# FFN down projection: one more k unit moved to the seven-product scheme in the second part's first column pair, with the DRAM store of prepared sums resized

A Trainium2 kernel in Tile, reviewed for correctness before it was run.

## The reference

~~~python
import jax, jax.numpy as jnp
from jax import lax
import numpy as np
D_MODEL = 2048
BATCH = 1
SEQ = 256
DEPTH = 2
N_MIXERS = 2
N_LAYERS_A = (DEPTH + N_MIXERS - 1) // N_MIXERS
N_LAYERS_B = DEPTH // N_MIXERS
CHUNK = 64
EPS = 1e-6
A_HEADS = 8
A_DV = D_MODEL // A_HEADS
A_DK = A_DV // 2
A_QK = A_HEADS * A_DK
A_V = A_HEADS * A_DV
A_IN = 2 * A_QK + 2 * A_V + 4 * A_HEADS
B_EXPAND = 128
B_HEADS = D_MODEL // B_EXPAND
B_DK = B_EXPAND
B_DV = D_MODEL // B_HEADS
B_F = B_HEADS * B_DK
B_V = B_HEADS * B_DV
B_IN = 3 * B_F + 2 * B_V
D_FF = 5504
CONV_W = 3
kernel_name = "hybrid_mlstm_hgrn2_convglu_encoder"
def rmsnorm(x, g):
    xf = x.astype(jnp.float32)
    xf = xf * lax.rsqrt(jnp.mean(xf * xf, axis=-1, keepdims=True) + EPS)
    return xf.astype(x.dtype) * g
def head_rmsnorm(y, g, n_heads):
    b, s, w = y.shape
    yf = y.astype(jnp.float32).reshape(b, s, n_heads, w // n_heads)
    yf = yf * lax.rsqrt(jnp.mean(yf * yf, axis=-1, keepdims=True) + EPS)
    return yf.reshape(b, s, w).astype(y.dtype) * g
def to_chunks(t):
    b, s = t.shape[0], t.shape[1]
    t = t.reshape((b, s // CHUNK, CHUNK) + t.shape[2:])
    perm = (1, 0, 3, 2) + tuple(range(4, t.ndim))
    return t.transpose(perm)
def from_chunks(t):
    nc, b, h, l, d = t.shape
    return t.transpose(1, 0, 3, 2, 4).reshape(b, nc * l, h, d)
def _mlstm_chunk(carry, xs):
    c_st, n_st, m_st = carry
    q, k, v, ig, lf = xs
    L = q.shape[2]
    b = jnp.cumsum(lf, axis=-1)
    g_tot = b[..., -1]
    lower = jnp.tril(jnp.ones((L, L), dtype=bool))
    d = jnp.where(lower, b[..., :, None] - b[..., None, :] + ig[..., None, :], -jnp.inf)
    m_inter = b + m_st[..., None]
    m_t = jnp.maximum(jnp.max(d, axis=-1), m_inter)
    s = jnp.einsum('bhtk,bhsk->bhts', q, k) * jnp.exp(d - m_t[..., None])
    w_inter = jnp.exp(m_inter - m_t)
    num = jnp.einsum('bhts,bhsv->bhtv', s, v) + w_inter[..., None] * jnp.einsum('bhtk,bhvk->bhtv', q, c_st)
    den = jnp.sum(s, axis=-1) + w_inter * jnp.einsum('bhtk,bhk->bht', q, n_st)
    h = num / jnp.maximum(jnp.abs(den), jnp.exp(-m_t))[..., None]
    a = g_tot[..., None] - b + ig
    m_new = jnp.maximum(g_tot + m_st, jnp.max(a, axis=-1))
    w_s = jnp.exp(a - m_new[..., None])
    decay = jnp.exp(g_tot + m_st - m_new)
    c_st = decay[..., None, None] * c_st + jnp.einsum('bhs,bhsv,bhsk->bhvk', w_s, v, k)
    n_st = decay[..., None] * n_st + jnp.einsum('bhs,bhsk->bhk', w_s, k)
    return (c_st, n_st, m_new), h
def mlstm_direction(q, k, v, ig, lf):
    b, _, h, dk = q.shape
    dv = v.shape[-1]
    init = (jnp.zeros((b, h, dv, dk), jnp.float32), jnp.zeros((b, h, dk), jnp.float32),
            jnp.zeros((b, h), jnp.float32))
    xs = (to_chunks(q), to_chunks(k), to_chunks(v), to_chunks(ig), to_chunks(lf))
    _, out = lax.scan(_mlstm_chunk, init, xs)
    return from_chunks(out)
def mlstm_mixer(hn, w_in, b_gate, head_g, w_out):
    b, s, _ = hn.shape
    p = hn @ w_in
    q, k, v, o, gates = jnp.split(p, [A_QK, 2 * A_QK, 2 * A_QK + A_V, 2 * A_QK + 2 * A_V], axis=-1)
    gates = (gates + b_gate).astype(jnp.float32).reshape(b, s, 4, A_HEADS)
    ig_f, lf_f = gates[:, :, 0], jax.nn.log_sigmoid(gates[:, :, 1])
    ig_b, lf_b = gates[:, :, 2], jax.nn.log_sigmoid(gates[:, :, 3])
    q = q.astype(jnp.float32).reshape(b, s, A_HEADS, A_DK) * (A_DK ** -0.5)
    k = k.astype(jnp.float32).reshape(b, s, A_HEADS, A_DK)
    v = v.astype(jnp.float32).reshape(b, s, A_HEADS, A_DV)
    fl = lambda t: jnp.flip(t, axis=1)
    y = mlstm_direction(q, k, v, ig_f, lf_f) + fl(mlstm_direction(fl(q), fl(k), fl(v), fl(ig_b), fl(lf_b)))
    y = y.reshape(b, s, A_V).astype(hn.dtype)
    y = head_rmsnorm(y, head_g, A_HEADS) * jax.nn.sigmoid(o)
    return y @ w_out
def _hgrn_chunk(s_st, xs):
    q, k, lf, v = xs
    L = q.shape[2]
    b = jnp.cumsum(lf, axis=2)
    lower = jnp.tril(jnp.ones((L, L), dtype=bool))
    rel = jnp.where(lower[:, :, None], b[:, :, :, None, :] - b[:, :, None, :, :], -jnp.inf)
    attn = jnp.einsum('bhtsk,bhsk->bhts', jnp.exp(rel) * q[:, :, :, None, :], k)
    o = jnp.einsum('bhts,bhsv->bhtv', attn, v) + jnp.einsum('bhtk,bhkv->bhtv', q * jnp.exp(b), s_st)
    b_end = b[:, :, -1]
    s_st = jnp.exp(b_end)[..., None] * s_st + jnp.einsum('bhsk,bhsv->bhkv', k * jnp.exp(b_end[:, :, None] - b), v)
    return s_st, o
def hgrn_direction(q, k, lf, v):
    b, _, h, dk = q.shape
    dv = v.shape[-1]
    init = jnp.zeros((b, h, dk, dv), jnp.float32)
    _, out = lax.scan(_hgrn_chunk, init, (to_chunks(q), to_chunks(k), to_chunks(lf), to_chunks(v)))
    return from_chunks(out)
def hgrn_mixer(hn, w_in, lb, head_g, w_out):
    b, s, _ = hn.shape
    p = hn @ w_in
    q, i, g, f_f, f_b = jnp.split(p, [B_F, B_F + B_V, B_F + 2 * B_V, 2 * B_F + 2 * B_V], axis=-1)
    log_lb, log_1mlb = jnp.log(lb), jnp.log1p(-lb)
    def gate(f):
        f = f.astype(jnp.float32)
        log_f = jnp.logaddexp(log_lb, log_1mlb + jax.nn.log_sigmoid(f))
        k = (1.0 - lb) * jax.nn.sigmoid(-f)
        return (k.reshape(b, s, B_HEADS, B_DK), log_f.reshape(b, s, B_HEADS, B_DK))
    k_f, lf_f = gate(f_f)
    k_b, lf_b = gate(f_b)
    q = q.astype(jnp.float32).reshape(b, s, B_HEADS, B_DK)
    v = i.astype(jnp.float32).reshape(b, s, B_HEADS, B_DV)
    fl = lambda t: jnp.flip(t, axis=1)
    y = hgrn_direction(q, k_f, lf_f, v) + fl(hgrn_direction(fl(q), fl(k_b), fl(lf_b), fl(v)))
    y = y.reshape(b, s, B_V).astype(hn.dtype)
    y = head_rmsnorm(y, head_g, B_HEADS) * jax.nn.silu(g)
    return y @ w_out
def conv_glu(hn, w_up, conv_w, conv_b, w_down):
    u = hn @ w_up
    a, v = jnp.split(u, 2, axis=-1)
    s = a.shape[1]
    pad = CONV_W // 2
    ap = jnp.pad(a, ((0, 0), (pad, pad), (0, 0)))
    c = conv_b
    for j in range(CONV_W):
        c = c + ap[:, j:j + s] * conv_w[j]
    return (jax.nn.gelu(c, approximate=False) * v) @ w_down
def setup_inputs(seed: int = 0) -> dict:
    key = jax.random.key(seed)
    ks = jax.random.split(key, 20)
    f32 = jnp.float32
    nrm = lambda k, shape, scale: jax.random.normal(k, shape, f32) * scale
    i_bias = -3.0 + 0.1 * jax.random.normal(ks[0], (N_LAYERS_A, 2, A_HEADS), f32)
    f_bias = jnp.linspace(3.0, 6.0, A_HEADS, dtype=f32) + 0.1 * jax.random.normal(ks[1], (N_LAYERS_A, 2, A_HEADS), f32)
    b_gate = jnp.stack([i_bias[:, 0], f_bias[:, 0], i_bias[:, 1], f_bias[:, 1]], axis=1).reshape(N_LAYERS_A, 4 * A_HEADS)
    return {
        "x": jax.random.normal(ks[2], (BATCH, SEQ, D_MODEL), f32),
        "norm_mix_g": 1.0 + nrm(ks[3], (DEPTH, D_MODEL), 0.02),
        "norm_ffn_g": 1.0 + nrm(ks[4], (DEPTH, D_MODEL), 0.02),
        "mlstm_w_in": nrm(ks[5], (N_LAYERS_A, D_MODEL, A_IN), D_MODEL ** -0.5),
        "mlstm_b_gate": b_gate,
        "mlstm_head_g": 1.0 + nrm(ks[6], (N_LAYERS_A, A_V), 0.02),
        "mlstm_w_out": nrm(ks[7], (N_LAYERS_A, A_V, D_MODEL), A_V ** -0.5),
        "hgrn_w_in": nrm(ks[8], (N_LAYERS_B, D_MODEL, B_IN), D_MODEL ** -0.5),
        "hgrn_lb": nrm(ks[9], (DEPTH, B_F), 0.5),
        "hgrn_head_g": 1.0 + nrm(ks[10], (N_LAYERS_B, B_V), 0.02),
        "hgrn_w_out": nrm(ks[11], (N_LAYERS_B, B_V, D_MODEL), B_V ** -0.5),
        "ffn_w_up": nrm(ks[12], (DEPTH, D_MODEL, 2 * D_FF), D_MODEL ** -0.5),
        "ffn_conv_w": nrm(ks[13], (DEPTH, CONV_W, D_FF), CONV_W ** -0.5),
        "ffn_conv_b": nrm(ks[14], (DEPTH, D_FF), 0.02),
        "ffn_w_down": nrm(ks[15], (DEPTH, D_FF, D_MODEL), D_FF ** -0.5),
        "final_g": 1.0 + nrm(ks[16], (D_MODEL,), 0.02),
    }
def reference(x, norm_mix_g, norm_ffn_g, mlstm_w_in, mlstm_b_gate, mlstm_head_g, mlstm_w_out,
              hgrn_w_in, hgrn_lb, hgrn_head_g, hgrn_w_out, ffn_w_up, ffn_conv_w, ffn_conv_b,
              ffn_w_down, final_g):
    sm = jax.nn.softmax(hgrn_lb.astype(jnp.float32), axis=0)
    lower_bounds = jnp.cumsum(sm, axis=0) - sm[0]
    h = x
    for layer in range(DEPTH):
        j = layer // N_MIXERS
        hn = rmsnorm(h, norm_mix_g[layer])
        if layer % N_MIXERS == 0:
            mix = mlstm_mixer(hn, mlstm_w_in[j], mlstm_b_gate[j], mlstm_head_g[j], mlstm_w_out[j])
        else:
            mix = hgrn_mixer(hn, hgrn_w_in[j], lower_bounds[layer], hgrn_head_g[j], hgrn_w_out[j])
        h = h + mix
        h = h + conv_glu(rmsnorm(h, norm_ffn_g[layer]), ffn_w_up[layer], ffn_conv_w[layer],
                         ffn_conv_b[layer], ffn_w_down[layer])
    return rmsnorm(h, final_g)
_drawn_inputs = setup_inputs
def setup_inputs(seed=0):
    import zlib
    import numpy as np
    out = dict(_drawn_inputs(seed))
    spreads = {}
    factors = {'mlstm_head_g': 3.77,
     'hgrn_head_g': 21.318,
     'ffn_conv_b': 3.556,
     'final_g': 8.444,
     'norm_ffn_g': 3.522}
    for name, (base, spread) in spreads.items():
        noise = np.random.default_rng([zlib.crc32(name.encode()), seed]).standard_normal(out[name].shape)
        drawn = base * np.exp(spread * noise) if base else spread * noise
        out[name] = __import__('jax').numpy.asarray(drawn.astype(out[name].dtype))
    for name, factor in factors.items():
        out[name] = (out[name] * factor).astype(out[name].dtype)
    return out
~~~

## The kernel before

This version passed the check below.

Parts that the change does not touch are left out, as marked.

~~~python
from contextlib import ExitStack
import numpy as np
import concourse.bass as bass
import concourse.tile as tile
from concourse import mybir
F32 = mybir.dt.float32
F32R = mybir.dt.float32r
I32 = mybir.dt.int32
AF = mybir.ActivationFunctionType
ALU = mybir.AluOpType
PSUM = bass.MemoryType.PSUM
P = 128
T = 256
D = 2048
KT = D // P
FT = 5504 // P
FA = 22
FB = FT - FA
AH = 8
BH = 16
EPS = 1e-6
QSCALE = 128 ** -0.5
BIG = 1.0e4
NEG = -3.0e38
_COLS = [
    ("mix_g", 2 * KT), ("ffn_g", 2 * KT), ("a_head_g", KT), ("b_head_g", KT),
    ("lb", 2 * KT), ("b_gate", 1), ("conv_b", 2 * FT), ("conv_w", 2 * 3 * FT),
]
OFF, _n = {}, 0
for _name, _w in _COLS:
    OFF[_name] = _n
    _n += _w
NPP = _n
STEP = 1.9
SPREAD = 2.4
LOOK = 3
RAW = 3
WB = 4
MORE = 2
MIX = 5
LEAD = 48
TEMP = 3
GATES = 4 * AH
SEVEN = (0, 1, 2, 3, 4, 5, 6, 7, 8), (0, 1, 2, 3, 4, 5, 6, 7)
FLY = 4
EARLY = 16.0
STORED = 2 * (len(SEVEN[0]) + len(SEVEN[1]) - 2)
BY_TRANSFERS = (6, 25.0), (14, 29.5)
FIRST = 12, 8
START = 26.0, 62.0
SCRATCH = 4096
SEVEN_MIX = (2, 4, 6)
QUAD = 32
LEVELS = (1, 2, 4, 8, 16, 32, 64)
FINE = 5
C_ID, C_LV = 0, 128
NKEPT = C_LV + FINE * QUAD
C_MF, C_MB, C_SUM = 0, 256, 512
NCST = NKEPT + C_SUM + 128
def trunk_kernel(ctx, tc, xT, x_d, fg_d, pp_d, cst_d, w_gate, w_first, w_aq, w_ak, w_av, w_ao, w_aout, w_ao2,
                 w_bq, w_bv, w_bg, w_bout, w_bo2, w_up, w_d0, w_d1, out, mscr, tscr):
    nc = tc.nc
    act, dve, pool, pe = nc.scalar, nc.vector, nc.gpsimd, nc.tensor
    keep = ctx.enter_context(tc.tile_pool(name="keep", bufs=1))
    wpool = ctx.enter_context(tc.tile_pool(name="wpool", bufs=1))
    ev = ctx.enter_context(tc.tile_pool(name="ev", bufs=1))
    psm = ctx.enter_context(tc.tile_pool(name="psm", bufs=4, space=PSUM))
    psa = ctx.enter_context(tc.tile_pool(name="psa", bufs=4, space=PSUM))
    pp = keep.tile([P, NPP], F32, name="pp")
    cst = keep.tile([P, NKEPT], F32, name="cst")
    ones = keep.tile([P, T], F32, name="ones")
    pad = keep.tile([P, 8], F32, name="pad")
    hmx = keep.tile([P, 2], F32, name="mhalf")
    hm = keep.tile([P, 2, D], F32, name="hm")
    ident = cst[:, C_ID:C_ID + P]
    def col(name, i):
        o = OFF[name] + i
        return pp[:, o:o + 1]
    def aux(name):
        return psa.tile([P, 512], F32, tag="aux", name=name)
    class Side:
        def __init__(self):
            self.now, self.jobs, self.behind = 0.0, [], []
        def push(self, gen, behind=False):
            (self.behind if behind else self.jobs).append([gen, self.now])
        def step(self, job):
            try:
                job[1] = self.now + (next(job[0]) or STEP)
            except StopIteration:
                (self.jobs if job in self.jobs else self.behind).remove(job)
        def tick(self, dt):
            self.now += dt
            for job in self.jobs + self.behind:
                if job[1] <= self.now:
                    self.step(job)
        def until(self, ready, behind=False):
            while not ready():
                them = self.jobs + self.behind if behind else list(self.jobs)
                assert them
                for job in them:
                    self.step(job)
        def drain(self):
            self.until(lambda: not self.jobs)
    side, held = Side(), []
    class Chunk:
        def __init__(self, kind, src, nk, x, done, before=None, swap=(), first=False, paced=False, hold=False):
            self.swap, self.first, self.paced, self.hold = swap, first, paced, hold
            self.kind, self.src, self.nk, self.x, self.done, self.before = kind, src, nk, x, done, before
            self.width = {"fm": 256, "tm": 512, "st": 512}[kind]
    pin = tc.keep_in_program_order
    turns = dict(w=0)
    def load_raw(src, b0, b1, start=nc.sync.dma_start):
        raw = wpool.tile([P, 2048], F32, tag="raw", bufs=RAW, name="raw")
        start(raw[:, :b1 - b0], src[:, b0:b1])
        return raw
    def split_weights(chunks):
        def parts(r, m, pin=lambda ins: ins, more=None):
            where, bufs = wpool, WB
            if more is not None:
                turns["w"] += 1
                if turns["w"] % 3 == 0:
                    where, bufs = more, MORE
            wh, wl = (where.tile([P, 1024], F32R, tag=n, bufs=bufs, name=n) for n in ("wh", "wl"))
# ... lines 124 to 135 left out
        for ch in chunks[1:]:
# ... lines 137 to 140 left out
            for b0 in range(0, total, 2048):
                b1 = min(total, b0 + 2048)
                raw = loaded.pop(0) if loaded else load_raw(ch.src, b0, b1, late if ch.paced else nc.sync.dma_start)
                for c0 in range(0, b1 - b0, 1024):
                    m = min(1024, b1 - b0 - c0)
                    at = b0 + c0 if ch is chunks[1] else total
                    if at == 0:
                        first.gate()
                    if at < LOOK * 1024:
                        wh, wl = parts(raw[:, c0:c0 + m], m, pin)
                    elif ch is chunks[2] and b0 == c0 == 0:
                        wh, wl = parts(raw[:, c0:c0 + m], m, first.behind_v)
                    else:
                        wh, wl = parts(raw[:, c0:c0 + m], m)
                    if at == (LOOK - 1) * 1024:
                        first.sums()
                    yield wh, wl, m // ch.width
    def temporary(pool_, name):
        return pool_.tile([P, 1536], F32, tag="avc", bufs=TEMP, name=name)
    def split_squares(ch, parts):
        units, raws, kept = (ch.nk + 1) // 2, {}, {}
        side.until(lambda: not ch.waits, True)
        def raw(u):
            if u not in raws and u < units:
                n = 1536 if u in ch.stored else min(2048, 1024 * ch.nk - 2048 * u)
                go = nc.sync.dma_start if ch.own is None else late
                raws[u] = load_raw(ch.src, 2048 * u, 2048 * u + n, go)
                if u in ch.stored:
                    go(raws[u][:, 1536:2048], ch.stored[u][:, 1536:2048])
                    if ch.own and u == 0:
                        kept[u] = [ch.pool.tile([P, 1024], F32, tag=n, bufs=MORE, name="T")[:, 0:m] for n, m in (("wh", 1024), ("wl", 512))]
                        go(kept[u][0], ch.stored[u][:, 0:1024])
                        go(kept[u][1], ch.stored[u][:, 1024:1536])
                    else:
                        T = temporary(ch.pool, "T")
# ... lines 176 to 185 left out
        for u in range(units):
            r = raw(u)
            yield *parts(r[:, 0:1024], 1024, more=ch.pool), 1
            if u + 1 in ch.seven and u + 1 not in ch.stored:
                combine(u + 1)
            if u in ch.seven:
                yield *parts(kept[u][0], 1024, more=ch.pool), 1
            if 2 * u + 1 < ch.nk:
                yield *parts(r[:, 1024:2048], 1024, more=ch.pool), 1
            if u in ch.seven:
                yield *parts(kept[u][1], 512, more=ch.pool), 1
    def banks():
        return [psm.tile([P, 512], F32, tag="mm", name="mm") for _ in range(2)]
    def squares_by_seven(ch, fetch, ready):
# ... lines 200 to 202 left out
        held.append(ch)
        def product(ps, x, w, stop, pin=lambda ins: ins):
            (xh, xl), (wh, wl) = x, w
            for i, (a, b) in enumerate(((xh, wh), (xh, wl), (xl, wh))):
                pin(pe.matmul(ps, a, b, start=id(ps) not in begun, stop=stop and i == 2))
                begun.add(id(ps))
        def half(x, t):
            return x[:, t * P:(t + 1) * P], x[:, T + t * P:T + (t + 1) * P]
        def block(p, i):
            return tuple(w[:, i * 512:(i + 1) * 512] for w in p)
        units, last = (ch.nk + 1) // 2, max(ch.seven)
        def tail(u):
            for _ in range(3):
# ... lines 216 to 223 left out
        for u in range(units):
            if ch.bank and u == units - 2:
                tail(u)
                held.pop()
# ... lines 228 to 239 left out
            def products(*them):
                for ps, x, w in them:
                    product(ps, x, w, u == last and ps in psm_)
                    side.tick(0.65)
            def piece():
# ... lines 245 to 247 left out
            B11, B22 = block(p[:2], 0), block(p[:2], 1)
            if u in ch.seven:
                S1, S3, S2, S4 = ch.sums(u)
                products((P1, A11, B11), (C12, S4, B22))
# ... lines 252 to 268 left out
    def stream(chunks):
# ... lines 270 to 277 left out
        for ch in chunks:
# ... lines 279 to 285 left out
            while k < ch.nk:
                fetch()
                wh, wl, n = ready.pop(0)
                if ch.kind == "fm":
                    ops = [(kk, f, part) for kk in range(n) for f in range(2) for part in "hl"]
                    for i in ch.swap:
                        i -= 2 * k
                        if 0 <= i < 2 * n - 1:
                            ops[2 * i + 1:2 * i + 3] = ops[2 * i + 2], ops[2 * i + 1]
                    hold = pin if ch.hold and k == 0 else lambda ins: ins
                    for kk, f, part in ops:
                        x = ch.x(k + kk)
                        c = kk * ch.width + f * P
                        if part == "h":
                            hold(pe.matmul(ps[f], wh[:, c:c + P], x, start=k + kk == 0, stop=False))
                            continue
# ... lines 302 to 306 left out
                for kk in range(n):
# ... lines 308 to 310 left out
                    ops = [(t, i) for t in range(2) for i in range(3)]
                    if ch.first and st:
                        ops.sort(key=lambda o: (0, 2, 1)[o[1]])
                    for t, i in ops:
                        a, w = ((0, wh), (0, wl), (T, wh))[i]
                        pe.matmul(ps[t], x[:, a + t * P:a + (t + 1) * P], w[:, c], start=st and i == 0, stop=sp and i == 2)
                    side.tick(1.3)
                    k += 1
            ch.done(ps)
    def split(dst, src, gcol, pin=lambda ins: ins):
        pin(act.activation(dst[:, 0:T], src, AF.Copy, scale=gcol))
        pin(dve.scalar_tensor_tensor(dst[:, T:2 * T], src, gcol, dst[:, 0:T].bitcast(F32), ALU.mult, ALU.subtract))
    def fm_sum(mp, ps, dst):
        b = mp.tile([P, T], F32, tag="b", bufs=3, name="b")
        act.copy(b, ps[:, T:2 * T])
        dve.tensor_tensor(dst, ps[:, 0:T], b, ALU.add)
    def fm_scaled(mp, ps, R, dst, scale=None):
# ... lines 328 to 330 left out
        else:
            dve.scalar_tensor_tensor(dst, dst, scale, R, ALU.mult, ALU.mult)
    def late(dst, src):
        tc.keep_in_program_order(nc.sync.dma_start(dst, src))
    class Norm:
        def __init__(self, gname, goff):
            self.g, self.o = gname, goff
            self.xs, self.rc_, self.R_ = [None] * KT, None, None
        def take(self, k, src, g=None, *pin):
            self.xs[k] = keep.tile([P, 2 * T], F32R, tag=f"xt{k}", name=f"xt{k}")
            split(self.xs[k], src, col(self.g, self.o + k) if g is None else g, *pin)
        def squares(self, c, pin=lambda ins: ins):
            if c == 0:
                self.ss = ev.tile([P, 2, 4], F32, tag="ss8", bufs=2, name="ss8")
            cs = slice(512 * c, 512 * c + 512)
            for t in range(2):
                square(hm[:, t, cs], self.ss[:, t, c:c + 1], pin)
        def total(self, pin=lambda ins: ins):
            ss = self.ss
            pin(dve.tensor_tensor(ss[:, :, 0:2], ss[:, :, 0:2], ss[:, :, 2:4], ALU.add))
# ... lines 351 to 354 left out
        def turn(self, c):
# ... lines 356 to 361 left out
            if c == 3:
                self.total()
                self.finish()
                self.spread()
        def two(self, k0, pz, pin=lambda ins: ins):
            for k in (k0, k0 + 1):
                for t in range(2):
# ... lines 369 to 372 left out
        def bank(self, ps, i):
# ... lines 374 to 380 left out
            for k0 in ((0, 2), (8, 10), (4, 6))[i]:
                self.two(k0, psm.tile([P, 512], F32, tag="mm", name="mm"), pin)
        def finish(self):
            sums = [self.ss[:, t, 0:1] for t in range(2)]
            rc = ev.tile([P, 2], F32, tag="rc", bufs=2, name="rc")
# ... lines 386 to 389 left out
        def spread(self):
            dg = ev.tile([P, T], F32, tag="dg", bufs=1, name="dg")
# ... lines 392 to 396 left out
            self.R_ = ev.tile([P, T], F32, tag="R", bufs=2, name="R")
            act.copy(self.R_, pr[:, 0:T])
        @property
        def R(self):
            side.until(lambda: self.R_ is not None)
            return self.R_
        @property
        def rc(self):
            side.until(lambda: self.rc_ is not None)
            return self.rc_
        def x(self, k):
            side.until(lambda: self.xs[k] is not None)
            return self.xs[k]
    class FinalNorm:
        def begin(self, mp):
            small = mp.tile([P, 64], F32, name="fss")
            self.ss = small[:, 0:8].rearrange("p (a b) -> p a b", a=2)
            self.rc = small[:, 8:10]
        def load(self):
            self.g = [keep.tile([P, 512], F32, tag=f"xt{c}", name=f"fg{c}") for c in range(4)]
# ... lines 417 to 437 left out
        def bank(self, ps, i):
# ... lines 439 to 443 left out
            if c == 2:
                sq = keep.tile([P, 512], F32, tag=f"xt{6 + t}", name="sq")
# ... lines 446 to 450 left out
            last = keep.tile([P, 512], F32, tag=f"xt{4 + t}", name="fl")
# ... lines 452 to 469 left out
    def square(src, total, pin=lambda ins: ins):
        jk = ev.tile([P, 512], F32, tag="jk", bufs=1, name="jk")
        pin(act.activation(jk, src, AF.Square, accum_out=total))
    def head_scale(ss, width):
        rs = ev.tile([P, 2], F32, tag="rs", bufs=6, name="rs")
# ... lines 475 to 486 left out
    def slot(j, name, more=None):
        where = keep if j < KT else more
        return where.tile([P, 2 * T], F32R, tag=f"yt{j}", name=f"{name}{j}")
    def token_sums(mp, i, a, b, S, last=None):
        m = 384 if last else 512
        sx = mp.tile([P, 2 * m], F32R, tag=f"sx{i}", name="sx")
# ... lines 493 to 501 left out
    def pair(src, nk, c0, x, sums, norm, seven):
        def part(t, c):
            o = 512 * (c0 + c)
            return hm[:, t, o:o + 512]
        def mid(ps):
            P1, P6, P7, P5 = ps
            u = ev.tile([P, 512], F32, tag="jk", bufs=1, name="u")
            act.copy(u, P1)
            dve.tensor_tensor(part(0, 0), part(0, 0), P1, ALU.add)
            dve.tensor_tensor(u, u, P6, ALU.add)
            dve.tensor_tensor(part(0, 1), part(0, 1), P5, ALU.add)
            dve.tensor_tensor(part(0, 1), part(0, 1), u, ALU.subtract)
            dve.tensor_tensor(part(1, 1), part(1, 1), P5, ALU.add)
            dve.tensor_tensor(u, u, P7, ALU.subtract)
            pool.tensor_tensor(part(1, 0), part(1, 0), u, ALU.add)
            pool.tensor_tensor(part(1, 1), part(1, 1), u, ALU.subtract)
        def done(ps):
            for i in (0, 2, 1, 3):
                h = part(i // 2, i % 2)
                dve.tensor_tensor(h, h, ps[i], ALU.add)
            if norm is not None:
                add(c0)
                side.push(second())
        def add(c):
            (norm.squares if ch.later else norm.add)(c)
        def second():
            yield 3.0
            add(c0 + 1)
        ch = Chunk("st", src, nk, x, done)
        ch.mid, ch.seven, ch.sums = mid, seven, sums
        ch.stored, ch.waits, ch.pool, ch.bank, ch.later, ch.own = {}, None, None, None, False, None
        return ch
    def prepare_by_transfers(todo, period):
        def unit(src, dst, left):
            late(dst, src)
            T2, T3, T4, T1 = (dst[:, j * 512:(j + 1) * 512] for j in range(4))
            B11, B12 = src[:, 0:512], src[:, 1536:2048]
            yield 12.0
            for out, in_ in ((T3, B12), (T1, B11), (T2, T3), (T4, T2)):
# ... lines 541 to 549 left out
    def prepare(mp, todo, start, period):
        loaded = []
        def load(i):
            if i < len(todo):
                n = ("wh", "wl")[i % 2]
                r = [mp.tile([P, 1024], F32, tag=n, bufs=MORE, name=f"p{n}") for _ in range(2)]
# ... lines 556 to 574 left out
    def mixed(at, w, w2, x, norm, close):
        c0, _, _, c3 = project(lambda c: w[c // 3], KT, x, norm)
        op, SX, first = ExitStack(), {}, c0.done
        def sums(u):
            side.until(lambda: u in SX)
            return SX[u]
        two, todo = pair(w2, KT, 1, x, sums, norm, SEVEN_MIX), []
        two.waits = []
        for i, u in enumerate(SEVEN_MIX):
            two.stored[u] = tscr[2 * STORED + at + i]
            two.waits.append(True)
            todo.append((w2[:, 2048 * u:2048 * (u + 1)], two.stored[u], two.waits))
        def token():
            for i, u in enumerate(SEVEN_MIX):
                f = temporary(two.pool, "f")
                for j in range(2):
                    y = x(2 * u + j).bitcast(F32)
                    dve.tensor_tensor(f[:, j * T:(j + 1) * T], y[:, 0:T], y[:, T:2 * T], ALU.add)
                SX[u] = token_sums(two.pool, i, f[:, 0:T], f[:, T:2 * T], f[:, 2 * T:4 * T])
                yield 5.0
        def done(ps):
            side.drain()
            close()
            two.pool = op.enter_context(tc.tile_pool(name="op", bufs=1))
            two.pool.tile([P, LEAD], F32, name="lead")
            first(ps)
            side.push(token())
        c0.done, c3.before = done, op.close
        return [c0, two, c3], todo
    def mlstm(norm, nxt):
        YT = [None] * KT
        H = 64
        stack, startup = ExitStack(), ExitStack()
        sp = startup.enter_context(tc.tile_pool(name="sp", bufs=1))
        gx = sp.tile([P, KT + KT * T], F32, name="gx")
        wg = sp.tile([P, KT * GATES], F32, name="wg")
# ... lines 611 to 613 left out
        def load(loaded, follower):
            raws = [keep.tile([P, 512], F32, tag=f"yt{k}", name=f"raw{k}") for k in range(KT)]
# ... lines 616 to 628 left out
            for b in (0, 2048):
                r = wpool.tile([P, 2048], F32, tag="raw", bufs=RAW, name="raw")
                loaded.append(r)
                for c in (0, 1024):
                    late(r[:, c:c + 1024], follower.src[:, b + c:b + c + 1024])
            for c in range(2):
                for t in range(2):
# ... lines 636 to 643 left out
        def begin():
            c = stack.enter_context(tc.tile_pool(name="cols", bufs=1))
            box["cc"] = c.tile([P, 2, H], F32, name="cc")
            box["emn"] = c.tile([P, 2, H], F32, name="emn")
            masks = box["masks"] = c.tile([P, NCST - NKEPT], F32, name="masks")
# ... lines 649 to 655 left out
            mp = box["mp"] = stack.enter_context(tc.tile_pool(name="ml", bufs=1))
            box["V"] = [mp.tile([P, 2, 2, 258], F32R, name=name) for name in ("Vh", "Vl")]
# ... lines 658 to 660 left out
        def gates(gs):
            with tc.tile_pool(name="gt", bufs=1) as gp:
                R = norm.R
                gz = gp.tile([P, T], F32, name="gz")
# ... lines 665 to 668 left out
                xf = gp.tile([H, T], F32, tag="xf", name="xf")
                e = gp.tile([H, T], F32, name="e")
                u = gp.tile([H, T], F32, tag="u", name="u")
                l = gp.tile([H, T], F32, tag="l", name="l")
                lf = gp.tile([H, T], F32, name="lf")
# ... lines 674 to 683 left out
                B = gp.tile([H, T], F32, tag="l", name="B")
# ... lines 685 to 691 left out
                C = gp.tile([H, T + 2], F32, name="C")
                M = gp.tile([H, T + 2], F32, tag="u", name="M")
                m = gp.tile([H, T], F32, tag="xf", name="m")
# ... lines 695 to 709 left out
        def two_parts(ps, name, scale=None):
            z = box["mp"].tile([P, T], F32, tag="qk", bufs=2, name="qk")
            zs = box["mp"].tile([P, 2 * T], F32R, tag=name, bufs=2, name=name)
# ... lines 713 to 716 left out
        def weights(hd):
            mp, cc = box["mp"], box["cc"]
            Mb = mp.tile([P, 2, T], F32, tag="Mb", bufs=2, name="Mb")
# ... lines 720 to 722 left out
            W = mp.tile([P, 768], F32, tag="W", bufs=2, name="W")
# ... lines 724 to 728 left out
        def head(st, j):
# ... lines 730 to 732 left out
            S = aux("S")
# ... lines 734 to 738 left out
            Wh = mp.tile([P, 768], F32R, tag="Wh", bufs=2, name="Wh")
            Wl = mp.tile([P, 768], F32R, tag="Wl", bufs=2, name="Wl")
# ... lines 741 to 743 left out
            y = mp.tile([P, 2, T], F32, tag="y", bufs=2, name="y")
            for t, dr, terms in ((0, 0, ((0, 0),)), (0, 1, ((384, 0), (512, 1))),
# ... lines 746 to 748 left out
                for i, (w, v) in enumerate(parts):
                    pe.matmul(pn[:, 0:258], w, v, start=(i == 0), stop=(i == len(parts) - 1))
                rd = mp.tile([P, 1], F32, tag="rd", bufs=4, name="rd")
                act.activation(rd, pn[:, 256:257], AF.Abs)
# ... lines 753 to 759 left out
            ss = mp.tile([P, 2], F32, tag="ss", bufs=2, name="ss")
            for t in range(2):
                jk = ev.tile([P, 512], F32, tag="jk", bufs=1, name="jk")
# ... lines 763 to 783 left out
        for pr in range(AH // 2):
            st = dict(pr=pr, y=[None, None], W=[None, None])
            def done_v(ps, pin=lambda ins: ins, st=st):
                Vh, Vl = box["V"]
                for t in range(2):
# ... lines 789 to 801 left out
            def done_o(ps, st=st):
                sg = box["mp"].tile([P, 2, 512], F32, tag="sg", bufs=1, name="sg")
# ... lines 804 to 813 left out
            def done_first(ps, done_v=done_v):
# ... lines 815 to 818 left out
                gs = ev.tile([P, T], F32, tag="gs", name="gs")
# ... lines 820 to 829 left out
            def behind_v(ins):
                tc.add_manual_dep(ins.ins, last[ins.ins.engine],
# ... lines 832 to 847 left out
        def yx(k):
            side.until(lambda: YT[k] is not None)
            return YT[k]
        them, todo = mixed(0, w_aout, w_ao2, yx, nxt, stack.close)
        return chunks + them, todo
    def hgrn(norm, nxt):
        YT = [None] * KT
        stack = ExitStack()
        box = {}
        def begin():
            mp = box["mp"] = stack.enter_context(tc.tile_pool(name="hg", bufs=1))
            box["turn"] = 0
            lb = box["lb"] = mp.tile([P, KT], F32, name="lb")
            oml = box["oml"] = mp.tile([P, KT], F32, name="oml")
            t0 = mp.tile([P, 2, KT], F32, name="t0")
            t1 = mp.tile([P, KT], F32, name="t1")
# ... lines 864 to 881 left out
        def take(hd, what, ps):
            mp = box["mp"]
            st = heads[hd]
            if what == 0:
                st["q"] = mp.tile([P, T], F32, tag="q", bufs=2, name="q")
                fm_scaled(mp, ps, norm.R, st["q"], box["oml"][:, hd:hd + 1])
                st["QK"] = mp.tile([P, 1152], F32, tag="QK", bufs=2, name="QK")
                st["G"] = mp.tile([P, 768], F32, tag="G0", bufs=2, name="G")
# ... lines 890 to 892 left out
            QZ, KZ, G = st["QK"][:, 0:512], st["QK"][:, 512:1024], st["G"]
            z = mp.tile([P, T], F32, tag="z", bufs=2, name="z")
# ... lines 895 to 903 left out
            else:
                st["ks"] = mp.tile([P, T], F32, tag="ks", bufs=2, name="ks")
                pool.tensor_tensor(st["ks"], KZ[:, 0:T], KZ[:, T:2 * T], ALU.add)
                side.push(head(hd))
        def head(hd):
            mp = box["mp"]
            st = heads[hd]
            while hd and "done" not in heads[hd - 1]:
                yield 0.3
            QZ, KZ = st["QK"][:, 0:640], st["QK"][:, 512:1152]
            q, ks, G = st["q"], st["ks"], st["G"]
            AT = mp.tile([P, 4, P], F32, tag="AT", bufs=2, name="AT")
            AD = mp.tile([P, 2, QUAD], F32, tag="AD", bufs=2, name="AD")
            def gather(h):
                i = box["turn"] % (4 + MIX)
                box["turn"] += 1
                if i < 4:
                    m = keep.tile([P, 2, T], F32, tag=f"yt{KT - 4 + i}", name=f"kq{i}")
                else:
                    m = mp.tile([P, 2, T], F32, tag="kq", bufs=MIX, name="kq")
# ... lines 924 to 938 left out
            for li, h in enumerate(LEVELS):
# ... lines 940 to 942 left out
                if h < 64:
                    ms.append(gather(2 * h))
                    n //= 2
                    G2 = mp.tile([P, 3 * n], F32, tag=f"G{h}", bufs=2, name="G2")
                    pool.tensor_tensor(G2, G[:, 0:6 * n:2], G[:, 1:6 * n:2], ALU.mult)
                    G = G2
# ... lines 949 to 953 left out
            pe.matmul(pa[:, 3 * P:4 * P], KZ[:, T + P:2 * T], QZ[:, 0:P], start=True, stop=True)
            product(pa[:, 0:T], *ms[6], 64, lambda b: (b // 2 ^ 1) * 64)
            product(pa[:, 0:T], *ms[5], QUAD, lambda b: (b ^ 1) * QUAD)
            product(pa[:, 0:T], ks, q, QUAD, lambda b: b * QUAD)
            for i in reversed(range(FINE)):
                product(pd[:, i * 64:(i + 1) * 64], *ms[i], QUAD, lambda b: b * QUAD)
            for j in range(4):
                o = slice(j * QUAD, (j + 1) * QUAD)
# ... lines 962 to 973 left out
            y = mp.tile([P, T], F32, tag="y", bufs=4, name="y")
            ss = mp.tile([P, 2], F32, tag="ss", bufs=2, name="ss")
# ... lines 976 to 980 left out
            for t in range(2):
                jk = ev.tile([P, 512], F32, tag="jk", bufs=1, name="jk")
# ... lines 983 to 1004 left out
        for qd in range(BH // 4):
            four = dict()
            def done_v(ps, four=four):
                four["V"] = box["mp"].tile([P, 2, 512], F32, tag="V", bufs=1, name="V")
                for t in range(2):
                    act.activation(four["V"][:, t], ps[t], AF.Copy, scale=norm.rc[:, t:t + 1])
            def done_g(ps, four=four, qd=qd):
                sg = four["sg"] = box["mp"].tile([P, 2, 512], F32, tag="sg", bufs=1, name="sg")
                for t in range(2):
                    act.activation(sg[:, t], ps[t], AF.Sigmoid, scale=norm.rc[:, t:t + 1])
                    dve.scalar_tensor_tensor(sg[:, t], ps[t], norm.rc[:, t:t + 1], sg[:, t], ALU.mult, ALU.mult)
                side.push(finish(qd, four))
            for i in range(6):
                if i == 3:
                    chunks.append(Chunk("tm", w_bv[qd], KT, norm.x, done_v))
                def done_i(ps, i=i, qd=qd):
                    for f in range(2):
                        r = 2 * i + f
                        take(4 * qd + r // 3, r % 3, ps[f])
                chunks.append(Chunk("fm", w_bq[6 * qd + i], KT, norm.x, done_i, begin if not chunks else None,
                                    swap=swaps.get((qd, i), (1, 13) if i == 3 else ())))
            for j in range(4):
                heads[4 * qd + j]["qd"] = four
            chunks.append(Chunk("tm", w_bg[qd], KT, norm.x, done_g))
        def yx(k):
            side.until(lambda: YT[k] is not None)
            return YT[k]
        them, todo = mixed(len(SEVEN_MIX), w_bout, w_bo2, yx, nxt, stack.close)
        return chunks + them, todo
    def ffn(layer, norm, nxt):
        stack = ExitStack()
        box = dict(n=STORED * layer)
        chunks, pairs, todo = [], [], []
        def begin():
            box["mp"] = stack.enter_context(tc.tile_pool(name="ff", bufs=1))
            box["mp"].tile([P, LEAD], F32, name="lead")
            for ch in pairs:
                ch.pool = box["mp"]
            if isinstance(nxt, FinalNorm):
                nxt.begin(box["mp"])
        def done_up(f, i, GT, SX, seven):
            def go(ps):
                mp, R = box["mp"], norm.R
                avc = temporary(mp, "avc")
                a, v, c = (avc[:, j * T:(j + 1) * T] for j in range(3))
                for z, p in ((a, ps[0]), (v, ps[1])):
                    act.copy(z, p[:, T:2 * T])
                    dve.tensor_tensor(z, p[:, 0:T], z, ALU.add)
                av = avc[:, 0:2 * T].rearrange("p (a b) -> p a b", a=2)
                dve.tensor_tensor(av, av, R.unsqueeze(1).broadcast_to([P, 2, T]), ALU.mult)
                cw = [col("conv_w", (layer * 3 + w) * FT + f) for w in range(3)]
                act.activation(c, a, AF.Identity, bias=col("conv_b", layer * FT + f), scale=cw[1])
                dve.scalar_tensor_tensor(c[:, 1:T], a[:, 0:T - 1], cw[0], c[:, 1:T], ALU.mult, ALU.add)
                dve.scalar_tensor_tensor(c[:, 0:T - 1], a[:, 1:T], cw[2], c[:, 0:T - 1], ALU.mult, ALU.add)
                act.activation(c, c, AF.Gelu)
                dve.tensor_tensor(c, c, v, ALU.mult)
                g = slot(i, "g", mp)
                act.copy(g[:, 0:T], c)
                dve.tensor_tensor(g[:, T:2 * T], c, g[:, 0:T].bitcast(F32), ALU.subtract)
                GT.append(g)
                if i % 2 and i // 2 in seven:
                    n = seven.index(i // 2)
                    z = GT[i - 1][:, P:T], GT[i - 1][:, T + P:2 * T]
                    SX[i // 2] = token_sums(mp, n, box["c"], c, avc[:, 0:2 * T], z)
                box["c"] = c
            return go
        for part, (f0, nf) in enumerate(((0, FA), (FA, FB))):
            GT, SX, seven = [], {}, SEVEN[part]
            def prep(part=part, nf=nf):
                if part == 0:
                    begin()
                n = BY_TRANSFERS[layer][0]
                jobs = todo[n:n + FIRST[layer]] if part == 0 else todo[n + FIRST[layer]:]
                start = 18.0 if part else START[layer]
                side.push(prepare(box["mp"], jobs, start, (nf * 10.4 - start - EARLY) / (len(jobs) + 0.2)), True)
            for i in range(nf):
                chunks.append(Chunk("fm", w_up[layer, f0 + i], KT, norm.x, done_up(f0 + i, i, GT, SX, seven),
                                    prep if i == 0 else None,
                                    swap=(0, 2) if part and i == 0 else (3,) if f0 + i == 1 else (), paced=True,
                                    hold=part == 1 and i == 0))
            for c0, src in ((0, w_d0[layer][:, f0 * 1024:(f0 + nf) * 1024]), (2, w_d1[layer][:, f0 * 1024:(f0 + nf) * 1024])):
                ch = pair(src, nf, c0, lambda k, GT=GT: GT[k], lambda u, SX=SX: SX[u], nxt if part else None, seven)
                ch.waits, ch.own = [], c0 == 0
                for u in seven:
                    if u != FLY:
                        ch.stored[u] = tscr[box["n"]]
                        ch.waits.append(True)
                        todo.append((src[:, 2048 * u:2048 * (u + 1)], tscr[box["n"]], ch.waits))
                        box["n"] += 1
                pairs.append(ch)
                chunks.append(ch)
            if part and isinstance(nxt, FinalNorm):
                pairs[-2].before = nxt.load
                pairs[-1].bank, pairs[-1].order = nxt.bank, range(4)
            elif part:
                pairs[-2].later = True
                pairs[-1].bank, pairs[-1].order = nxt.bank, (0, 2, 1, 3)
        def sums_ahead(mine):
            n, period = BY_TRANSFERS[layer]
            side.push(prepare_by_transfers(mine + todo[:n], period), True)
        return chunks, stack.close, sums_ahead
    pool.memset(ones, 1.0)
    pool.memset(hmx, -0.5)
    pool.memset(pad, 0.0)
    pool.memset(pad[:, 0:4:2], 1.0)
    idle = aux("idle")
    for i in range(90):
        o = i % 4 * QUAD
        pe.matmul(idle[o:o + QUAD, 0:53], ones[:, 0:QUAD], ones[:, 0:53], start=True, stop=True)
    n0, n1, n2, n3 = Norm("mix_g", 0), Norm("ffn_g", 0), Norm("mix_g", KT), Norm("ffn_g", KT)
    nf = FinalNorm()
    chunks, mine = mlstm(n0, n1)
    c, close0, ahead0 = ffn(0, n1, n2)
    chunks[6].before = lambda: ahead0(mine)
    chunks += c
    c, other = hgrn(n2, n3)
    b = c[0].before
    def swap():
        close0()
        b()
    c[0].before = swap
    d, close1, ahead1 = ffn(1, n3, nf)
    c[1].before = lambda: ahead1(other)
    chunks += c + d
    stream(chunks)
    close1()
def _cols(w, width):
    K, N = w.shape
    v = w.reshape(K // P, P, N // width, width).transpose(2, 1, 0, 3)
    return np.ascontiguousarray(v).reshape(N // width, P, (K // P) * width)
def _pcol(v):
    return np.asarray(v).reshape(-1, P).T
def _constants():
    c = np.zeros((P, NCST), np.float32)
    s, t = np.arange(P)[:, None], np.arange(P)[None, :]
    c[:, C_ID:C_ID + P] = s == t
    for i, r in enumerate((0, 64, 32, 96)):
        for h in range(AH):
            c[i * AH + h:P:4 * AH, NKEPT + C_SUM + r + h] = 1.0
    c[:, NKEPT + C_MF:NKEPT + C_MF + P] = np.where(s > t, BIG, 0.0)
    c[:, NKEPT + C_MB + P:NKEPT + C_MB + 2 * P] = np.where(s < t, BIG, 0.0)
    for i, h in enumerate(LEVELS[:FINE]):
        same = (s // (2 * h) == t // (2 * h)) & (s // h != t // h)
        c[:, C_LV + i * QUAD:C_LV + (i + 1) * QUAD] = same[:QUAD, :QUAD][np.arange(P) % QUAD]
    return c
def layout(x, norm_mix_g, norm_ffn_g, mlstm_w_in, mlstm_b_gate, mlstm_head_g, mlstm_w_out, hgrn_w_in, hgrn_lb,
           hgrn_head_g, hgrn_w_out, ffn_w_up, ffn_conv_w, ffn_conv_b, ffn_w_down, final_g):
    A = np.asarray
    wa, wb = A(mlstm_w_in)[0], A(hgrn_w_in)[0]
    bg = np.zeros((P, 1), np.float32)
    for i, r in enumerate((0, 64, 32, 96)):
        bg[r:r + AH, 0] = A(mlstm_b_gate)[0, i * AH:(i + 1) * AH]
    down = A(ffn_w_down).reshape(2, FT, P, 4, 512)
    def squares(v):
        m = len(v) // 2
        w = v[:2 * m].reshape(m, 2, P, 2, 512)
        w = np.stack([w[:, 0, :, 0], w[:, 1, :, 1], w[:, 1, :, 0], w[:, 0, :, 1]], axis=2)
        w = w.transpose(1, 0, 2, 3).reshape(P, m * 2048)
        return np.ascontiguousarray(np.concatenate([w, v[2 * m:].transpose(1, 0, 2, 3).reshape(P, -1)], axis=1))
# ... lines 1164 to 1188 left out
def build(nc, ins, out_shape=(2, P, D), **kw):
    ap = {k: nc.dram_tensor("in_" + k, a.shape, mybir.dt.from_np(a.dtype), kind="ExternalInput").ap()
          for k, a in ins.items()}
    out = nc.dram_tensor("out", out_shape, F32, kind="ExternalOutput").ap()
    mscr = nc.dram_tensor("mscr", (64, T), F32, kind="Internal").ap()
    tscr = nc.dram_tensor("tscr", (2 * (STORED + len(SEVEN_MIX)), P, 2048), F32, kind="Internal").ap()
# ... lines 1195 to 1210 left out
~~~

## The change

The down projection multiplies 2x2 blocks with seven products instead of eight for the k units listed in `SEVEN`. The change adds unit 8 to the second part of each layer, but only for the first column pair. The second pair keeps eight units, because its last units are handed over to the norm that follows. One more set of weight sums per layer is prepared and kept in `tscr`, so `STORED` grows from 30 to 31, and the tensor engine saves one product group per layer.

~~~diff
--- before.py
+++ after.py
@@ -40,12 +40,12 @@
 MIX = 5
 LEAD = 48
 TEMP = 3
 GATES = 4 * AH
-SEVEN = (0, 1, 2, 3, 4, 5, 6, 7, 8), (0, 1, 2, 3, 4, 5, 6, 7)
+SEVEN = (0, 1, 2, 3, 4, 5, 6, 7, 8), (0, 1, 2, 3, 4, 5, 6, 7, 8)
 FLY = 4
 EARLY = 16.0
-STORED = 2 * (len(SEVEN[0]) + len(SEVEN[1]) - 2)
+STORED = 2 * (len(SEVEN[0]) + len(SEVEN[1]) - 2) - 1
 BY_TRANSFERS = (6, 25.0), (14, 29.5)
 FIRST = 12, 8
 START = 26.0, 62.0
 SCRATCH = 4096
@@ -1082,11 +1082,11 @@
                                     prep if i == 0 else None,
                                     swap=(0, 2) if part and i == 0 else (3,) if f0 + i == 1 else (), paced=True,
                                     hold=part == 1 and i == 0))
             for c0, src in ((0, w_d0[layer][:, f0 * 1024:(f0 + nf) * 1024]), (2, w_d1[layer][:, f0 * 1024:(f0 + nf) * 1024])):
-                ch = pair(src, nf, c0, lambda k, GT=GT: GT[k], lambda u, SX=SX: SX[u], nxt if part else None, seven)
+                ch = pair(src, nf, c0, lambda k, GT=GT: GT[k], lambda u, SX=SX: SX[u], nxt if part else None, seven[:8] if part and c0 else seven)
                 ch.waits, ch.own = [], c0 == 0
-                for u in seven:
+                for u in ch.seven:
                     if u != FLY:
                         ch.stored[u] = tscr[box["n"]]
                         ch.waits.append(True)
                         todo.append((src[:, 2048 * u:2048 * (u + 1)], tscr[box["n"]], ch.waits))
~~~

## The check

The check is the build for the chip, then a run in the instruction-level simulator with its race detector on. The run must end, and the outputs must be finite and agree with the reference within bounds. The ways it can end:

A. it passes
B. a data race: two accesses to the same memory (SBUF, PSUM or DRAM) that nothing orders, a PSUM bank conflict among them
C. a semaphore race: a wait that different increments can meet, or an increment or clear that is not ordered with a wait and can change what the wait sees
D. deadlock or hang: instructions wait on each other for ever, whether the build finds the cycle, the simulator stops, or the run times out
E. NaN or inf turns up in an output or on the way
F. wrong values: finite, but they differ from the reference by more than the check allows
G. a read of memory that was never written or still holds another tile's data, or an access out of bounds
H. the build refuses the kernel: no space, an operand or instruction that the hardware rules do not allow, or a check of the builder such as low-precision accumulation
I. the chip stops the program with an error

## The review, before the run

**DRAM slots for prepared sums.** Each layer fills `tscr[box["n"]]` from `STORED * layer`. Part 0 stores 8 units (nine less `FLY`) for each of two pairs, 16 in all. Part 1 now stores 8 for `c0 == 0` and 7 for `c0 == 2`. The total is 31, and `2 * (9 + 9 - 2) - 1` is 31. Layer 1 uses 31..61 and `mixed` uses `2 * STORED + at + i`, which is 62..67. The tensor has `2 * (31 + 3)` = 68 entries, so nothing overlaps or runs out.

**Units and shapes.** Part 1 has `nk` = 21, so there are 11 units and the last is a half. Unit 8 covers columns 16384..18432 of 21504. It is a full pair in `squares`, where `m` = 21. `for u in ch.seven` now agrees with what each pair consumes: the second pair neither stores nor waits for unit 8.

**Token sums.** `done_up` gets the full nine-entry `seven`. At i = 17 it writes `SX[8]` with n = 8, which is the tag `sx8`. Part 0 already uses that tag at the same width, so no space is added. The old `sx8` is last read by part 0's second pair, and Tile orders the new first write behind that release. The second pair leaves `SX[8]` unread, which is harmless.

**PSUM groups.** `last = max(ch.seven)` becomes 8 for the first pair. That pair has no `bank`, so the branch `if ch.bank and u == units - 2` is not taken. Part 0 already runs 11 units with last = 8. The second pair still has last = 7 and its tail at unit 9. The `stop` flags and `mid` follow `last`.

**Rotation of weight slots.** `turns["w"] % 3` decides which `wh`/`wl` tiles come from the two-slot pool. The first pair of part 1 now makes 9·4 + 2 + 1 = 39 calls instead of 37, so later phases move.
- Pairs with `own` true, which also put `kept[0]` in that pool, start at phases 1, 0, 2, 1. Before they started at 1, 0, 0, 2, so every phase had already run.
- Second pairs start at 2, 0, 0, 1, against 2, 1, 1, 0 before. These too are known phases.
- The hgrn `mixed` pair moves from phase 2 to phase 1, which is new. Its loads use plain `nc.sync.dma_start`, with no pinned order and no `kept` tiles under the `wh`/`wl` tags, so a cycle is hard to form.

**Pacing of `prepare`: least trust.** Jobs in part 1 go from 12 to 13 in layer 0 and from 8 to 9 in layer 1. The layer 0 period falls from 184.4/12.2 = 15.1 to 184.4/13.2 = 14.0. The nominal end is 18 + 13.2·13.97 ≈ 202.4, as before. The down weights start about 8 to 10 units before 218.4, so the slack is nearly unchanged.

Each job takes both slots of one tag. If a job were still open when `kept[0]` or a pinned `late` load is traced, a store pinned behind that load could close a cycle. `side.until(lambda: not ch.waits, True)` waits only for the pair's own jobs. The body of `prepare` is not shown, so this is closed only by the margin `EARLY`. The odd job count makes the last job use `wh` instead of `wl`, but `kept[0]` needs one slot of each tag either way.

**Ordering of stores and reads.** The new unit uses the same `late` DMAs, tracked tiles and `waits` entries as the other units. The Trainium skill's page "DMA: Bandwidth & Descriptors" says that two DMAs on one queue are not ordered by the queue. The order therefore comes from Tile's dependencies, as in the version that passed.

**Numerics.** One more unit out of eleven, on one column pair, uses sums and differences in the same split form. The extra rounding is small beside what the other units already contribute. No new dtype or operand rule appears.

**Slices at the tail.** `n = 1536 if u in ch.stored` is valid for unit 8, and unit 10 still loads 1024 columns.

Chances: A 82%, B 2%, C 1%, D 8%, E 1%, F 2%, G 2%, H 2%, I 0%.

Forecast: A

## The result

The version gave wrong values.

~~~text
output 0 (1, 256, 2048): relative error 2.560e-01 (under 2e-2 is asked for); farthest at (0, 148, 1024): 1.765066146850586 for 18.23337745666504
~~~

## Why

**The fault.** The token sums of a seven-product unit in the FFN are not kept only in their own tile. `done_up` also hands `token_sums` a piece of the activations as storage:

`z = GT[i - 1][:, P:T], GT[i - 1][:, T + P:2 * T]`
`SX[i // 2] = token_sums(mp, n, box["c"], c, avc[:, 0:2 * T], z)`

In `token_sums`, `z` arrives as `last`, and `m = 384 if last else 512` sizes the tile. A unit has four sums, `S1, S3, S2, S4`, of 128 token columns each. 384 columns hold only three, so the fourth goes into `z`. The lines that write it are left out. The other argument with room, `avc[:, 0:2 * T]`, is a temporary of the rotating tag `avc`, reused by later chunks before the products run, so it cannot keep the sum.

**What `z` held.** `half(x, t)` returns `x[:, t * P:(t + 1) * P], x[:, T + t * P:T + (t + 1) * P]`. With P = 128 and T = 256, `z` is exactly `half(GT[i - 1], 1)`: tokens 128..255 of the unit's first k tile, high and low parts. In the 2x2 block scheme this is A21. The seven products work on A11, A12, A22 and the four sums, and never use A21 by itself. Overwriting it requires that every later reader of that unit uses the seven products.

**What the change broke.** Before it, both pairs of a part received the same `seven`. Now part 1 calls `done_up` with nine units, while the second pair gets `seven[:8] if part and c0 else seven`.

1. At i = 17, i // 2 is 8, which is in the nine-unit `seven`. One sum is written over A21 in `GT[16]`.
2. The first pair (`c0 == 0`) treats unit 8 with seven products and does not miss A21.
3. The second pair (`c0 == 2`) has no unit 8 in `ch.seven`, so it multiplies that unit plainly. It reads `GT[16]` for t = 1 and gets a sum instead of A21.

The bytes are written, belong to the right tile and are ordered by Tile. Nothing complains until the numbers are compared.

**Fit with the message.** In the plain product A21 enters only tokens 128..255. The second pair writes `o = 512 * (c0 + c)` for c0 = 2, so columns 1024..2047. The farthest element, token 148 and column 1024, lies in that quarter. The fault occurs in both layers, and layer 0's error also passes through hgrn and the second FFN.

**Corroboration.** In `mixed`, the chunks `c0` and `c3` read every k tile plainly beside the pair. There `token_sums` is called without `last`, so the tile has room for all four sums, 512 columns each for the high and the low parts, and x stays whole.

**What has nothing to do with it.** The new `STORED` and `for u in ch.seven` agree with each other: 31 slots per layer, 62..67 for `mixed`, 68 in all.

**Repair.** No repair is shown. Going back to eight units in part 1 is the version that passed. To keep the ninth unit in the first pair alone, part 1's unit 8 can leave A21 whole: call `token_sums` for it without `z`, as `mixed` does (not run). That choice must not read `part` inside `go`, because `go` runs after the loop over `part` has ended; `f`, which `done_up` already receives, tells the two parts apart. It widens the `sx8` tile by 256 fp32, 1 KiB per partition. Whether the `ff` pool has that space is not settled. Giving the second pair all nine units would also stop the bad read, but whether its tail and handover to the norm allow it is not shown.

The evidence does not settle which of the four sums lies in `z`, nor how much of the 0.256 each layer contributes.

## On a chip

Wrong values from the same overwrite would be expected on a chip, with no error, because the overwrite and the later read are ordered and legal and only the data is not what the plain product needs. This rests on the code; nothing was run on a chip.

## The review in hindsight

The step that failed is "The second pair leaves `SX[8]` unread, which is harmless." The review took `SX[8]` to be the only thing that `token_sums` produces. It traced the tag `sx8` and its width but not the last argument of the same call.

Two shown lines would have exposed it before any run. `m = 384 if last else 512` leaves room for three of the four sums, and `z = GT[i - 1][:, P:T], GT[i - 1][:, T + P:2 * T]` names the activation block that takes the fourth. Comparing `z` with `half` identifies it as A21, which the second pair now reads plainly for unit 8. The call in `mixed`, which omits `last` where plain chunks share x, points the same way.

The slot count of `tscr` was worked out correctly. "Units and shapes" checked stored weights and waits per pair, but not the activations that the two pairs share. The least trust went to the pacing of `prepare`, and wrong values got 2%.

## What to carry to other kernels

When a change lets two consumers of one buffer use different algorithms, check whether the producer has already altered that buffer for one of them. For every scratch or storage argument of a helper, ask which live data it aliases and who still reads it in its original form. An in-place reuse that is correctly ordered trips neither the race detector nor the checks on memory; here only the comparison with the reference showed it.
